# A change to a kernel

A Trainium2 kernel in raw Bass for eight cores. Each change is traced through the code before it is run; then its result is given, and at the end why.

## The inputs

From the reference program:

~~~python
D_MODEL = 2048
BATCH = 8
SEQ = 2048
DEPTH = 2
N_META = 16
MLSTM_W = D_MODEL // 2
CONV_W = D_MODEL - MLSTM_W
MLSTM_HEADS = 4
DV = MLSTM_W // MLSTM_HEADS
DQK = DV // 2
QK_W = MLSTM_HEADS * DQK
CHUNK = 64
CONV_K = 3
D_FF = -(-8 * D_MODEL // (3 * 256)) * 256
GATE_CAP = 15.0
EPS = 1e-6
SPLIT_SIZES = (QK_W, QK_W, MLSTM_W, MLSTM_W, MLSTM_HEADS, MLSTM_HEADS, CONV_W, CONV_W, CONV_W)
D_IN = sum(SPLIT_SIZES)
kernel_name = "hymba_mlstm_shortconv_swiglu"
def setup_inputs(seed: int = 0) -> dict:
    key = jax.random.key(seed)
    ks = jax.random.split(key, 14)
    nrm = lambda k, shape, s: jax.random.normal(k, shape, jnp.float32) * s
    gain = lambda k, shape: 1.0 + 0.02 * jax.random.normal(k, shape, jnp.float32)
    b_i = nrm(ks[4], (DEPTH, MLSTM_HEADS), 0.1)
    b_f = 3.0 + nrm(ks[5], (DEPTH, MLSTM_HEADS), 0.5)
    return {
        "x": nrm(ks[0], (BATCH, SEQ, D_MODEL), 1.0),
        "meta_tokens": nrm(ks[1], (N_META, D_MODEL), 1.0),
        "norm_mix_w": gain(ks[2], (DEPTH, D_MODEL)),
        "w_in": nrm(ks[3], (DEPTH, D_MODEL, D_IN), D_MODEL ** -0.5),
        "b_gates": jnp.concatenate([b_i, b_f], axis=-1),
        "conv_w": nrm(ks[6], (DEPTH, CONV_K, CONV_W), CONV_K ** -0.5),
        "mlstm_norm_w": gain(ks[7], (DEPTH, MLSTM_W)),
        "w_out": nrm(ks[8], (DEPTH, D_MODEL, D_MODEL), D_MODEL ** -0.5),
        "norm_ffn_w": gain(ks[9], (DEPTH, D_MODEL)),
        "w_gate": nrm(ks[10], (DEPTH, D_MODEL, D_FF), D_MODEL ** -0.5),
        "w_up": nrm(ks[11], (DEPTH, D_MODEL, D_FF), D_MODEL ** -0.5),
        "w_down": nrm(ks[12], (DEPTH, D_FF, D_MODEL), D_FF ** -0.5),
        "norm_final_w": gain(ks[13], (D_MODEL,)),
    }
~~~

## The kernel

This version passes the check below.

~~~python
from contextlib import ExitStack
import numpy as np
import concourse.bass as bass
import concourse.mybir as mybir
from concourse.bass_utils import run_bass_kernel_spmd
F32 = mybir.dt.float32
BF16 = mybir.dt.bfloat16
AF = mybir.ActivationFunctionType
ALU = mybir.AluOpType
D = 2048
KC = 16
NH = 4
DQK = 128
DV = 256
DFF = 5632
NX = 1024
NM = 16
T = NX + NM
EPS = 1e-6
GATE_CAP = 15.0
ENGS = ("sync", "scalar", "vector", "gpsimd", "tensor")
C_NMW, C_NFW, C_NFIN, C_MNW, C_CVW, C_BG, NCOLS = 0, 32, 64, 80, 96, 144, 160
FF_BLOCKS = [(0, 15), (15, 15), (30, 14)]
GROUPS = [[(0, 348), (348, 346), (694, 346)], [(0, 512), (512, 512)]]
X_GROUPS = [(NM, 512), (NM + 512, 512)]
SEGS = [0, NM, 348, 512, 528, 694, T]
CHUNKS = [[(0, NM)] + [(NM + 128 * i, 128) for i in range(8)], [(128 * i, 128) for i in range(8)]]
NSLOT = 4
PLANS = [
    [("v", 0), ("qk", 0), ("v", 1), ("qk", 1), ("og", 0), ("conv", 0), ("og", 1), ("qk", 2), ("v", 2), ("og", 2),
     ("conv", 1), ("qk", 3), ("v", 3), ("og", 3), ("conv", 2), ("conv", 3)],
    [("v", 0), ("qk", 0), ("og", 0), ("v", 1), ("qk", 1), ("conv", 0), ("og", 1), ("qk", 2), ("v", 2), ("og", 2),
     ("qk", 3), ("v", 3), ("og", 3), ("conv", 1), ("conv", 2), ("conv", 3)],
]
SLOT_COLS = 256
V0_COLS = SLOT_COLS + 8
class Buf:
    __slots__ = ("name", "w", "rs", "excl")
    def __init__(self, name, excl=False):
        self.name = name
        self.w = None
        self.rs = []
        self.excl = excl
class Op:
    __slots__ = ("eng", "fn", "deps", "dma_key", "signal", "count", "group")
    def __init__(self, eng, fn, dma_key, group):
        self.eng = eng
        self.fn = fn
        self.deps = []
        self.dma_key = dma_key
        self.signal = dma_key is not None
        self.count = None
        self.group = group
class Prog:
    def __init__(self):
        self.ops = {e: [] for e in ENGS}
    def op(self, eng, fn, reads=(), writes=(), dma_key=None, group=None):
        o = Op(eng, fn, dma_key, group)
        deps = {}
        def add(p):
            if p is None:
                return
            if p.eng == "tensor" and eng == "tensor":
                return
            if group is not None and p.group == group:
                return
            deps[id(p)] = p
        for r in reads:
            add(r.w)
            if r.excl:
                for rd in r.rs:
                    if rd.eng != eng:
                        add(rd)
        for w in writes:
            add(w.w)
            for rd in w.rs:
                add(rd)
        for w in writes:
            w.w = o
            w.rs = []
        for r in reads:
            if dma_key is None:
                r.rs = [rd for rd in r.rs if rd.eng != eng or rd.dma_key is not None]
            r.rs.append(o)
        deps.pop(id(o), None)
        o.deps = list(deps.values())
        for p in o.deps:
            p.signal = True
        self.ops[eng].append(o)
        return o
    def dma_keys(self):
        ks = set()
        for e in ENGS:
            for o in self.ops[e]:
                if o.dma_key is not None:
                    ks.add(o.dma_key)
        return sorted(ks)
    def emit(self, sems):
        cnt = {}
        for e in ENGS:
            for o in self.ops[e]:
                if not o.signal:
                    continue
                key = ("dma", o.dma_key) if o.dma_key is not None else ("eng", e)
                cnt[key] = cnt.get(key, 0) + (16 if o.dma_key is not None else 1)
                o.count = (key, cnt[key])
        def run(e):
            def body(engobj):
                seen = {}
                for o in self.ops[e]:
                    need = {}
                    for p in o.deps:
                        k, v = p.count
                        if seen.get(k, 0) >= v:
                            continue
                        if need.get(k, 0) < v:
                            need[k] = v
                    for k, v in need.items():
                        engobj.wait_ge(sems[k], v)
                        seen[k] = v
                    ins = o.fn(engobj)
                    if o.signal:
                        k, v = o.count
                        ins.then_inc(sems[k], 16 if k[0] == "dma" else 1)
            return body
        return {e: run(e) for e in ENGS}
def heads_layout():
    q0, k0, v0, o0, g0, u0, b0, c0 = 0, 512, 1024, 2048, 3072, 3080, 4104, 5128
    def cols_of(base, i, w):
        return np.arange(base + i * w, base + (i + 1) * w)
    def qk(h):
        return np.concatenate([cols_of(q0, h, 128), cols_of(k0, h, 128)])
    def v(h):
        return cols_of(v0, h, 256)
    def og(h):
        return cols_of(o0, h, 256)
    def conv(p):
        a, b = 2 * p, 2 * p + 1
        return [np.concatenate([cols_of(u0, a, 128), cols_of(c0, a, 128)]),
                np.concatenate([cols_of(b0, a, 128), cols_of(u0, b, 128)]),
                np.concatenate([cols_of(c0, b, 128), cols_of(b0, b, 128)])]
    at = {"qk": qk, "v": v, "og": og}
    v0g = np.concatenate([v(0), np.arange(g0, g0 + 8)])
    rest = []
    for kind, i in PLANS[0]:
        if (kind, i) != ("v", 0):
            rest += conv(i) if kind == "conv" else [at[kind](i)]
    return v0g, rest
def build_nc():
    nc = bass.Bass("TRN2", target_bir_lowering=False)
    def din(name, shape):
        return nc.dram_tensor(name, shape, F32, kind="ExternalInput").ap()
    x_d = din("x", [2 * NX, D])
    meta_d = din("meta", [NM, D])
    w_v0_d = din("w_v0", [2, 128, KC * V0_COLS])
    w_in_d = din("w_in", [2, 23, 128, KC * SLOT_COLS])
    w_out_d = din("w_out", [2, 8, 128, KC * SLOT_COLS])
    w_gu_d = din("w_gu", [2, 44, 128, KC * SLOT_COLS])
    w_dn_d = [din(f"w_dn{i}", [2, 8, 128, nb * SLOT_COLS]) for i, (tb, nb) in enumerate(FF_BLOCKS)]
    cols_d = din("cols", [128, NCOLS])
    cst_d = din("cst", [128, 512])
    out_d = nc.dram_tensor("out", [2 * NX, D], F32, kind="ExternalOutput").ap()
    cst_s = [nc.dram_tensor(f"cst_keep{l}", [128, NH * (DV + 1)], F32, kind="Internal").ap() for l in range(2)]
    P = Prog()
    es = ExitStack()
    with es:
        sb = lambda name, shape, dt: es.enter_context(nc.sbuf_tensor(name, shape, dt))
        hT = sb("hT", [128, KC, T], F32)
        hb = sb("hb", [128, KC, T], BF16)
        mx = sb("mx", [128, KC, T], BF16)
        wb = [sb(f"wb{i}", [128, KC * (V0_COLS if i == 0 else SLOT_COLS)], BF16) for i in range(NSLOT)]
        QK_N = 2 * 2 * T
        VT_N = 2 * 9 * (DV + 2)
        qv = sb("qv", [128, QK_N + VT_N], BF16)
        SW = 516
        scr = sb("scr", [128, 3, SW], F32)
        rrow = sb("rrow", [128, T], F32)
        acc = sb("acc", [128, T], F32)
        rcol = sb("rcol", [128, 9], F32)
        ssq = sb("ssq", [128, 9], F32)
        cst = sb("cst_sb", [128, 384], F32)
        cols = sb("cols_sb", [128, NCOLS], F32)
        ident_bf = sb("ident_bf", [128, 128], BF16)
        U_bf = sb("U_bf", [128, 128], BF16)
        eps_col = sb("eps_col", [128, 1], F32)
        one_col = sb("one_col", [128, 1], F32)
        graw = sb("graw", [128, 9, 8], F32)
        gth = sb("gth", [128, 9, 8], F32)
        gli = sb("gli", [128, 9, 4], F32)
        glf = sb("glf", [128, 9, 4], F32)
        gcol = sb("gcol", [128, 9, 4], F32)
        bcol = sb("bcol", [128, 9, 4], F32)
        gres = sb("gres", [128, 9, 4], F32)
        glf3 = sb("glf3", [128, 3, 9, 4], BF16)
        cstate = sb("cstate", [128, NH, DV + 1], F32)
        cbf = sb("cbf", [128, DV + 2], BF16)
        ctail = sb("ctail", [128, 16, 2], F32)
        ebc = sb("ebc", [128, 128], F32)
        tmpm = sb("tmpm", [128, 128], F32)
        atm = sb("atm", [128, 128], F32)
        swt = sb("swt", [128, 128], BF16)
        qtil = sb("qtil", [128, 128], BF16)
        ktil = sb("ktil", [128, 128], BF16)
        hmn = sb("hmn", [128, DV], BF16)
        ep = sb("ep", [128, 8], F32)
        banks = [es.enter_context(nc.psum_tensor(f"bank{i}", [128, 512], F32)) for i in range(8)]
        ident_f = cst[:, 0:128]
        maskneg = cst[:, 128:256]
        ones_f = cst[:, 256:384]
        def grid(name, n, m):
            return [[Buf(f"{name}{i}_{j}") for j in range(m)] for i in range(n)]
        b_hT, b_hb, b_mx = grid("hT", KC, 6), grid("hb", KC, 6), grid("mx", KC, 6)
        b_wb = [Buf(f"wb{i}") for i in range(NSLOT)]
        b_qk, b_vt = [Buf("qk0"), Buf("qk1")], [Buf("vt0"), Buf("vt1")]
        b_scr = [Buf(f"scr{i}") for i in range(3)]
        b_r = [Buf(f"r{g}") for g in range(6)]
        b_acc = [Buf(f"acc{g}") for g in range(6)]
        b_rcol = [Buf(f"rcol{c}") for c in range(9)]
        b_bank = [Buf(f"bank{i}", excl=True) for i in range(8)]
        b_cst, b_cols, b_idb, b_ub, b_eps = Buf("cst"), Buf("cols"), Buf("idb"), Buf("ub"), Buf("eps")
        b_graw, b_gth, b_gli, b_glf, b_gcol, b_bcol, b_gres, b_glf3 = (
            Buf(n) for n in ("graw", "gth", "gli", "glf", "gcol", "bcol", "gres", "glf3"))
        b_cstate = [Buf(f"cst{i}") for i in range(NH)]
        b_keep = [Buf("keep0"), Buf("keep1")]
        b_cbf, b_ctail = Buf("cbf"), [Buf(f"ctail{i}") for i in range(16)]
        b_ebc, b_tmpm, b_atm, b_swt, b_qtil, b_ktil, b_hmn, b_ep = (
            Buf(n) for n in ("ebc", "tmpm", "atm", "swt", "qtil", "ktil", "hmn", "ep"))
        def mm(out, lhsT, rhs, start, stop, reads, writes):
            P.op("tensor", lambda e: e.matmul(out, lhsT=lhsT, rhs=rhs, start=start, stop=stop), reads, writes)
        def tr(out, in_, ident, reads, writes):
            P.op("tensor", lambda e: e.transpose(out, in_, ident), reads, writes)
        def act(out, in_, func, reads, writes, bias=None, scale=None, accum_out=None):
            kw = {}
            if bias is not None:
                kw["bias"] = bias
            if scale is not None:
                kw["scale"] = scale
            if accum_out is not None:
                kw["accum_out"] = accum_out
            P.op("scalar", lambda e: e.activation(out, in_, func, **kw), reads, writes)
        def tt(out, in0, in1, op, reads, writes):
            P.op("vector", lambda e: e.tensor_tensor(out, in0, in1, op), reads, writes)
        def stt(out, in0, scalar, in1, op0, op1, reads, writes):
            P.op("vector", lambda e: e.scalar_tensor_tensor(out, in0, scalar, in1, op0, op1), reads, writes)
        def ts(out, in0, s1, s2, op0, op1, reads, writes):
            if s2 is None:
                P.op("vector", lambda e: e.tensor_scalar(out, in0, s1, None, op0), reads, writes)
            else:
                P.op("vector", lambda e: e.tensor_scalar(out, in0, s1, s2, op0, op1), reads, writes)
        def cp(out, in_, reads, writes, eng="vector"):
            if eng == "scalar":
                act(out, in_, AF.Copy, reads, writes)
            else:
                P.op("vector", lambda e: e.tensor_copy(out, in_), reads, writes)
        def memset(ap, val, writes):
            P.op("vector", lambda e: e.memset(ap, val), (), writes)
        def dma(eng, out, in_, reads, writes, key):
            P.op(eng, lambda e: e.dma_start(out=out, in_=in_), reads, writes, dma_key=key)
        stream = []
        for hf in range(2):
            for l in range(2):
                place, n = {}, 0
                for what in PLANS[0][1:]:
                    place[what] = n
                    n += 3 if what[0] == "conv" else 1
                stream.append((w_v0_d[l], KC * V0_COLS))
                for what in PLANS[l][1:]:
                    for i in range(3 if what[0] == "conv" else 1):
                        stream.append((w_in_d[l, place[what] + i], KC * SLOT_COLS))
                stream += [(w_out_d[l, i], KC * SLOT_COLS) for i in range(8)]
                for bi, (tb, nb) in enumerate(FF_BLOCKS):
                    stream += [(w_gu_d[l, tb + j], KC * SLOT_COLS) for j in range(nb)]
                    stream += [(w_dn_d[bi][l, i], nb * SLOT_COLS) for i in range(8)]
        wst = {"use": 0, "load": 0}
        def wfetch():
            i = wst["load"]
            if i < len(stream):
                s = i % NSLOT
                src, n = stream[i]
                dma("gpsimd", wb[s][:, 0:n], src, (), [b_wb[s]], f"wb{s}")
                wst["load"] = i + 1
        def wuse(width=SLOT_COLS):
            s = wst["use"] % NSLOT
            wst["use"] += 1
            return (lambda k, off, n: wb[s][:, k * width + off:k * width + off + n]), b_wb[s]
        ring = {"i": 0, "set": [0, 1, 2, 3, 4]}
        def next_bank():
            st = ring["set"]
            b = st[ring["i"] % len(st)]
            ring["i"] += 1
            return b
        pend = {"later": [], "steps": None, "credit": 0.0, "rate": 0.0}
        def after(n, fn):
            pend["later"].append([n, fn])
        def run_later(every=False):
            due = []
            for item in pend["later"]:
                item[0] -= 1
                if item[0] <= 0 or every:
                    due.append(item)
            pend["later"] = [i for i in pend["later"] if i not in due]
            for item in due:
                item[1]()
        at = {"og": -1, "qk": -1, "v": -1, "A": -1, "B": -1, "s": 0}
        def step_ready():
            nch, s = len(cur["chunks"]), at["s"]
            if pend["steps"] is None:
                return False
            t0, n = cur["chunks"][(s - 2) % nch]
            ok_c = s < 2 or at["og"] >= len(cur["groups"]) * ((s - 2) // nch) + over(t0, n)[-1]
            ok_b = not 1 <= s <= NH * nch or at["v"] >= (s - 1) // nch
            ok_a = s >= NH * nch or at["qk"] >= s // nch
            return ok_a and ok_b and ok_c
        def run_step():
            if next(pend["steps"], None) is None:
                pend["steps"] = None
            at["s"] += 1
        def steps_until(what, h):
            while at[what] < h:
                assert step_ready()
                run_step()
                pend["credit"] -= 1.0
        def tick(weight=1.0):
            run_later()
            if pend["steps"] is not None:
                pend["credit"] = min(pend["credit"] + pend["rate"] * weight, 3.0)
                while pend["credit"] >= 1.0 and step_ready():
                    pend["credit"] -= 1.0
                    run_step()
        cur = {"hf": 0, "groups": GROUPS[0], "chunks": CHUNKS[0]}
        def segs(t0, n):
            return [i for i in range(len(SEGS) - 1) if t0 < SEGS[i + 1] and SEGS[i] < t0 + n]
        def on(bufs, g):
            return [bufs[i] for i in segs(*cur["groups"][g])]
        def over(t0, n):
            return [g for g, (a, m) in enumerate(cur["groups"]) if t0 < a + m and a < t0 + n]
        def unit(wap, bw, off, src, bsrc, order, g):
            t0, tn = cur["groups"][g]
            b = next_bank()
            for i, k in enumerate(order):
                mm(banks[b][:, 0:tn], wap(k, off, 128), src[:, k, t0:t0 + tn], i == 0, i == len(order) - 1,
                   [bw] + on(bsrc[k], g), [b_bank[b]])
            return b
        ALLK = list(range(KC))
        def norm_row(g):
            t0, tn = cur["groups"][g]
            b = next_bank()
            mm(banks[b][:, 0:tn], ones_f, acc[:, t0:t0 + tn], True, True, [b_cst] + on(b_acc, g), [b_bank[b]])
            act(rrow[:, t0:t0 + tn], banks[b][:, 0:tn], AF.Ln, [b_bank[b], b_eps], on(b_r, g), bias=eps_col[:, 0:1], scale=1.0 / D)
            act(rrow[:, t0:t0 + tn], rrow[:, t0:t0 + tn], AF.Exp, on(b_r, g), on(b_r, g), scale=-0.5)
        def norm_col(g):
            cs = [c for c, (t0, n) in enumerate(cur["chunks"]) if over(t0, n) and over(t0, n)[-1] == g]
            b = next_bank()
            for c in cs:
                t0, n = cur["chunks"][c]
                mm(banks[b][0:n, c:c + 1], acc[:, t0:t0 + n], ones_f[:, 0:1], True, True,
                   [b_cst] + [b_acc[i] for i in segs(t0, n)], [b_bank[b]])
            parts = [[c] for c in cs if cur["chunks"][c][1] < 128] + [[c for c in cs if cur["chunks"][c][1] == 128]]
            for p in parts:
                if not p:
                    continue
                n = cur["chunks"][p[0]][1]
                o, bf = rcol[0:n, p[0]:p[-1] + 1], [b_rcol[c] for c in p]
                act(o, banks[b][0:n, p[0]:p[-1] + 1], AF.Ln, [b_bank[b], b_eps], bf, bias=eps_col[0:n, 0:1], scale=1.0 / D)
                act(o, o, AF.Exp, bf, bf, scale=-0.5)
        def residual(f, g, b, wcol, final):
            t0, tn = cur["groups"][g]
            h = hT[:, f, t0:t0 + tn]
            tt(h, banks[b][:, 0:tn], h, ALU.add, [b_bank[b]], on(b_hT[f], g))
            if wcol is None:
                return
            a = acc[:, t0:t0 + tn]
            if f == 0:
                act(a, h, AF.Square, on(b_hT[f], g), on(b_acc, g))
            else:
                si = (f * len(cur["groups"]) + g) % 3
                sq = scr[:, si, 0:tn]
                act(sq, h, AF.Square, on(b_hT[f], g), [b_scr[si]])
                tt(a, a, sq, ALU.add, [b_scr[si]], on(b_acc, g))
            w = cols[:, wcol + f:wcol + f + 1]
            if final:
                act(h, h, AF.Copy, [b_cols], on(b_hT[f], g), scale=w)
            else:
                act(hb[:, f, t0:t0 + tn], h, AF.Copy, [b_cols] + on(b_hT[f], g), on(b_hb[f], g), scale=w)
        def stage(j):
            return mx[:, 4 * j:4 * j + 4, :].rearrange("p a b -> p (a b)").bitcast(F32), [b for k in range(4 * j, 4 * j + 4) for b in b_mx[k]]
        def qv_stage(j):
            return qv[:, 4096 * j:4096 * (j + 1)].bitcast(F32), b_qk + b_vt
        def fetch_x(hf, c, st, bst, key):
            t0, n = CHUNKS[hf][c]
            if hf == 0 and c == 0:
                src = meta_d[:, :]
            else:
                r0 = hf * NX + 128 * (c - (1 if hf == 0 else 0))
                src = x_d[r0:r0 + 128, :]
            dma("gpsimd" if hf == 0 else "sync", st[0:n, 0:D], src, (), bst, key)
        def load_tile(c, st, bst, wcol):
            t0, n = cur["chunks"][c]
            gs = segs(t0, n)
            junk = scr[:, :, :].rearrange("p a b -> p (a b)").bitcast(BF16)
            act(junk[0:n, 0:D], st[0:n, 0:D], AF.Square, bst, b_scr + [b_rcol[c]], accum_out=ssq[0:n, c:c + 1])
            o = rcol[0:n, c:c + 1]
            act(o, ssq[0:n, c:c + 1], AF.Ln, [b_rcol[c], b_eps], [b_rcol[c]], bias=eps_col[0:n, 0:1], scale=1.0 / D)
            act(o, o, AF.Exp, [b_rcol[c]], [b_rcol[c]], scale=-0.5)
            for kq in range(4):
                b = next_bank()
                for j in range(4):
                    k = 4 * kq + j
                    tr(banks[b][:, n * j:n * j + n], st[0:n, 128 * k:128 * k + 128], ident_f[0:n, 0:n],
                       bst + [b_cst], [b_bank[b]])
                pv = banks[b][:, 0:4 * n].rearrange("p (a b) -> p a b", a=4)
                ks = range(4 * kq, 4 * kq + 4)
                cp(hT[:, 4 * kq:4 * kq + 4, t0:t0 + n], pv, [b_bank[b]], [b_hT[k][g] for k in ks for g in gs],
                   eng="scalar" if kq % 2 else "vector")
                wv = cols[:, wcol + 4 * kq:wcol + 4 * kq + 4].unsqueeze(2).broadcast_to([128, 4, n])
                tt(hb[:, 4 * kq:4 * kq + 4, t0:t0 + n], pv, wv, ALU.mult, [b_bank[b], b_cols],
                   [b_hb[k][g] for k in ks for g in gs])
            if c > 0:
                row_of(c - 1)
        def row_of(c):
            t0, n = cur["chunks"][c]
            gs = segs(t0, n)
            b = next_bank()
            tr(banks[b][:, 0:n], rcol[0:n, c:c + 1].broadcast_to([n, 128]), ident_f[0:n, 0:n], [b_rcol[c], b_cst], [b_bank[b]])
            cp(rrow[:, t0:t0 + n], banks[b][:, 0:n], [b_bank[b]], [b_r[g] for g in gs])
        def store_tile(hf, groups, i, st, bst, key):
            c = i + (1 if hf == 0 else 0)
            t0, n = CHUNKS[hf][c]
            gs = segs(t0, n)
            for kq in range(4):
                b = next_bank()
                for j in range(4):
                    k = 4 * kq + j
                    tr(banks[b][:, 128 * j:128 * j + 128], hT[:, k, t0:t0 + 128], ident_f,
                       [b_hT[k][g] for g in gs] + [b_cst], [b_bank[b]])
                o = st[:, 512 * kq:512 * kq + 512]
                if kq % 2:
                    act(o, banks[b][:, :], AF.Copy, [b_bank[b], b_rcol[c]], bst, scale=rcol[:, c:c + 1])
                else:
                    ts(o, banks[b][:, :], rcol[:, c:c + 1], None, ALU.mult, None, [b_bank[b], b_rcol[c]], bst)
            r0 = hf * NX + 128 * i
            dma("sync", out_d[r0:r0 + 128, :], st[:, 0:D], bst, (), key)
        qk_v = qv[:, 0:QK_N].rearrange("p (h s t) -> p h s t", h=2, s=2)
        vt = qv[:, QK_N:QK_N + VT_N].rearrange("p (h c d) -> p h c d", h=2, c=9)
        def v_unit(h, wap, bw, width, c, l):
            par = h % 2
            steps_until("B", h - 2)
            if c == len(cur["chunks"]) - 1:
                at["v"] = h
            t0, n = cur["chunks"][c]
            gs = segs(t0, n)
            b = next_bank()
            for k in range(KC):
                mm(banks[b][0:n, 0:width], hb[:, k, t0:t0 + n], wap(k, 0, width), k == 0, k == KC - 1,
                   [b_hb[k][g] for g in gs] + [bw], [b_bank[b]])
            act(vt[0:n, par, c, 0:DV], banks[b][0:n, 0:DV], AF.Copy, [b_bank[b], b_rcol[c]], [b_vt[par]],
                scale=rcol[0:n, c:c + 1])
            if width > SLOT_COLS:
                stt(graw[0:n, c, :], banks[b][0:n, DV:DV + 8], rcol[0:n, c:c + 1], cols[0:n, C_BG + 8 * l:C_BG + 8 * l + 8],
                    ALU.mult, ALU.add, [b_bank[b], b_rcol[c], b_cols], [b_graw])
            tick(0.75)
        def qk_units(h, wap, bw, g):
            par = h % 2
            steps_until("A", h - 2)
            if g == len(cur["groups"]) - 1:
                at["qk"] = h
            t0, tn = cur["groups"][g]
            b = unit(wap, bw, 0, hb, b_hb, ALLK, g)
            stt(qk_v[:, par, 0, t0:t0 + tn], banks[b][:, 0:tn], DQK ** -0.5, rrow[:, t0:t0 + tn], ALU.mult, ALU.mult,
                [b_bank[b]] + on(b_r, g), [b_qk[par]])
            tick()
            b = unit(wap, bw, 128, hb, b_hb, ALLK, g)
            tt(qk_v[:, par, 1, t0:t0 + tn], banks[b][:, 0:tn], rrow[:, t0:t0 + tn], ALU.mult, [b_bank[b]] + on(b_r, g), [b_qk[par]])
            tick()
        def og_slot(h):
            wap, bw = wuse()
            for g, (t0, tn) in enumerate(cur["groups"]):
                for j in range(2):
                    b = unit(wap, bw, 128 * j, hb, b_hb, ALLK, g)
                    s = scr[:, 2 - j, 0:tn]
                    tt(s, banks[b][:, 0:tn], rrow[:, t0:t0 + tn], ALU.mult, [b_bank[b]] + on(b_r, g), [b_scr[2 - j]])
                    if j == 1:
                        for jj in range(2):
                            act(mx[:, 2 * h + jj, t0:t0 + tn], scr[:, 2 - jj, 0:tn], AF.Sigmoid, [b_scr[2 - jj]], on(b_mx[2 * h + jj], g))
                        at["og"] = len(cur["groups"]) * h + g
                    tick()
            wfetch()
        def conv_pair(l, hf, p):
            ws = [wuse()]
            for cc in range(2):
                c = 2 * p + cc
                ws.append(wuse())
                at = [(0, 0), (0, 128), (1, 0)] if cc == 0 else [(1, 128), (2, 0), (2, 128)]
                (u_s, u_o), (c_s, c_o), (b_s, b_o) = at
                wc = [cols[:, C_CVW + l * 24 + j * 8 + c:C_CVW + l * 24 + j * 8 + c + 1] for j in range(3)]
                for g, (t0, tn) in enumerate(cur["groups"]):
                    ai = g % 2
                    a, bA = scr[:, ai, :], b_scr[ai]
                    cb, bC = scr[:, 2, 0:tn], b_scr[2]
                    r2, r1 = acc[:, t0:t0 + tn], rrow[:, t0:t0 + tn]
                    b = unit(ws[u_s][0], ws[u_s][1], u_o, hb, b_hb, ALLK, g)
                    if g > 0:
                        pn = cur["groups"][g - 1][1]
                        cp(a[:, 0:2], scr[:, 1 - ai, pn:pn + 2], [b_scr[1 - ai]], [bA])
                    elif hf == 0:
                        memset(a[:, 0:2], 0.0, [bA])
                    else:
                        cp(a[:, 0:2], ctail[:, l * 8 + c, :], [b_ctail[l * 8 + c]], [bA])
                    tt(a[:, 2:2 + tn], banks[b][:, 0:tn], r2, ALU.mult, [b_bank[b]] + on(b_acc, g), [bA])
                    tick()
                    b = unit(ws[c_s][0], ws[c_s][1], c_o, hb, b_hb, ALLK, g)
                    tt(a[:, 2:2 + tn], banks[b][:, 0:tn], a[:, 2:2 + tn], ALU.mult, [b_bank[b]], [bA])
                    tick()
                    b = unit(ws[b_s][0], ws[b_s][1], b_o, hb, b_hb, ALLK, g)
                    ts(cb, a[:, 2:2 + tn], wc[2], None, ALU.mult, None, [bA, b_cols], [bC])
                    stt(cb, a[:, 1:1 + tn], wc[1], cb, ALU.mult, ALU.add, [bA, b_cols], [bC])
                    stt(cb, a[:, 0:tn], wc[0], cb, ALU.mult, ALU.add, [bA, b_cols], [bC])
                    if hf == 0 and g == len(cur["groups"]) - 1:
                        cp(ctail[:, l * 8 + c, :], a[:, tn:tn + 2], [bA], [b_ctail[l * 8 + c]])
                    tt(cb, cb, r1, ALU.mult, on(b_r, g), [bC])
                    tt(mx[:, 8 + c, t0:t0 + tn], banks[b][:, 0:tn], cb, ALU.mult, [b_bank[b], bC], on(b_mx[8 + c], g))
                    tick()
                if cc == 0:
                    wfetch()
            wfetch()
            wfetch()
        def gates_chain():
            act(gth[:, :, :], graw[:, :, :], AF.Tanh, [b_graw], [b_gth], scale=1.0 / GATE_CAP)
            ts(gli[:, :, :], gth[:, :, 0:4], GATE_CAP, None, ALU.mult, None, [b_gth], [b_gli])
            act(glf[:, :, :], gth[:, :, 4:8], AF.Exp, [b_gth], [b_glf], scale=-GATE_CAP)
            act(glf[:, :, :], glf[:, :, :], AF.Ln, [b_glf, b_eps], [b_glf], bias=one_col[:, 0:1])
            ts(glf[:, :, :], glf[:, :, :], -1.0, None, ALU.mult, None, [b_glf], [b_glf])
            ts(glf3[:, 0, :, :], glf[:, :, :], 1.0, None, ALU.mult, None, [b_glf], [b_glf3])
            tt(gres[:, :, :], glf[:, :, :], glf3[:, 0, :, :], ALU.subtract, [b_glf, b_glf3], [b_gres])
            ts(glf3[:, 1, :, :], gres[:, :, :], 1.0, None, ALU.mult, None, [b_gres], [b_glf3])
            tt(gres[:, :, :], gres[:, :, :], glf3[:, 1, :, :], ALU.subtract, [b_glf3], [b_gres])
            ts(glf3[:, 2, :, :], gres[:, :, :], 1.0, None, ALU.mult, None, [b_gres], [b_glf3])
        def gates_sum():
            b = next_bank()
            for c, (t0, n) in enumerate(cur["chunks"]):
                for i3 in range(3):
                    mm(banks[b][0:n, 4 * c:4 * c + 4], U_bf[0:n, 0:n], glf3[0:n, i3, c, :], i3 == 0, i3 == 2,
                       [b_ub, b_glf3], [b_bank[b]])
            nch = len(cur["chunks"])
            c0 = 0
            if cur["chunks"][0][1] < 128:
                n = cur["chunks"][0][1]
                cp(bcol[0:n, 0, :], banks[b][0:n, 0:4], [b_bank[b]], [b_bcol])
                c0 = 1
            cp(bcol[:, c0:nch, :], banks[b][:, 4 * c0:4 * nch].rearrange("p (a b) -> p a b", b=4), [b_bank[b]], [b_bcol])
            tt(gcol[:, 0:nch, :], gli[:, 0:nch, :], bcol[:, 0:nch, :], ALU.subtract, [b_gli, b_bcol], [b_gcol])
        def mlstm_steps(l, hf):
            MBA, MBN, MBC = 5, 6, 7
            bA, bN, bC = b_bank[MBA], b_bank[MBN], b_bank[MBC]
            Bbc_r = banks[MBA][:, 0:128]
            kps_r = banks[MBA][:, 128:192].bitcast(BF16)
            ST_r = banks[MBA][:, 256:384]
            hmT_r = [banks[MBA][:, 384 + 64 * j:448 + 64 * j].bitcast(BF16) for j in range(2)]
            num_r = banks[MBN]
            dC_r = banks[MBC]
            chunks, groups = cur["chunks"], cur["groups"]
            todo = [(h, c) for h in range(NH) for c in range(len(chunks))]
            ns = len(todo)
            if hf > 0:
                cp(cbf[:, 0:DV + 1], cstate[:, 0, :], [b_cstate[0]], [b_cbf], eng="scalar")
            for s in range(ns + 2):
                hasC, hasB, hasA = 0 <= s - 2 < ns, 0 <= s - 1 < ns, s < ns
                if hasB:
                    hB, cB = todo[s - 1]
                    if cB == len(chunks) - 1:
                        at["B"] = hB
                    nB = chunks[cB][1]
                    pB = hB % 2
                    firstB = (hf == 0 and cB == 0)
                    vB = vt[0:nB, pB, cB, 0:DV + 1]
                    if not firstB:
                        mm(num_r[0:nB, 0:DV + 1], qtil[:, 0:nB], cbf[:, 0:DV + 1], True, False, [b_qtil, b_cbf], [bN])
                    mm(num_r[0:nB, 0:DV + 1], swt[0:nB, 0:nB], vB, firstB, True, [b_swt, b_vt[pB]], [bN])
                    mm(dC_r[:, 0:DV + 1], ktil[0:nB, :], vB, True, True, [b_ktil, b_vt[pB]], [bC])
                if hasA:
                    hA, cA = todo[s]
                    if cA == len(chunks) - 1:
                        at["A"] = hA
                    tA, nA = chunks[cA]
                    pA = hA % 2
                    firstA = (hf == 0 and cA == 0)
                    qA, kA = qk_v[:, pA, 0, tA:tA + nA], qk_v[:, pA, 1, tA:tA + nA]
                    tr(Bbc_r[:, 0:nA], bcol[0:nA, cA, hA:hA + 1].broadcast_to([nA, 128]), ident_f[0:nA, 0:nA], [b_bcol, b_cst], [bA])
                    mm(ST_r[0:nA, 0:nA], kA, qA, True, True, [b_qk[pA]], [bA])
                    tr(kps_r[0:nA, :], kA, ident_bf[:, :], [b_qk[pA], b_idb], [bA])
                if hasC:
                    hC, cC = todo[s - 2]
                    tC, nC = chunks[cC]
                    gC = segs(tC, nC)
                    for j in range(2):
                        tr(hmT_r[j][:, 0:nC], hmn[0:nC, 128 * j:128 * j + 128], ident_bf[0:nC, 0:nC], [b_hmn, b_idb], [bA])
                if hasA:
                    stt(tmpm[0:nA, 0:nA], Bbc_r[0:nA, 0:nA], gcol[0:nA, cA, hA:hA + 1], maskneg[0:nA, 0:nA], ALU.add, ALU.add,
                        [bA, b_gcol, b_cst], [b_tmpm])
                if hasB:
                    cst_h = cstate[:, hB, :]
                    if firstB:
                        cp(cst_h, dC_r[:, 0:DV + 1], [bC], [b_cstate[hB]])
                    else:
                        stt(cst_h, cst_h, ebc[:, nB - 1:nB], dC_r[:, 0:DV + 1], ALU.mult, ALU.add, [b_ebc, bC], [b_cstate[hB]])
                if hasA:
                    act(atm[0:nA, 0:nA], tmpm[0:nA, 0:nA], AF.Exp, [b_tmpm], [b_atm])
                    act(ebc[:, 0:nA], Bbc_r[:, 0:nA], AF.Exp, [bA], [b_ebc])
                    tt(swt[0:nA, 0:nA], ST_r[0:nA, 0:nA], atm[0:nA, 0:nA], ALU.mult, [bA, b_atm], [b_swt])
                    ts(ktil[0:nA, :], kps_r[0:nA, :], atm[0:nA, nA - 1:nA], None, ALU.mult, None, [bA, b_atm], [b_ktil])
                if hasB:
                    n = nB
                    act(ep[0:n, 1:2], num_r[0:n, DV:DV + 1], AF.Square, [bN], [b_ep])
                    act(hmn[0:n, :], num_r[0:n, 0:DV], AF.Square, [bN], [b_hmn, b_ep], accum_out=ep[0:n, 0:1])
                    if cB + 1 < len(chunks):
                        cp(cbf[:, 0:DV + 1], cst_h, [b_cstate[hB]], [b_cbf], eng="scalar")
                    elif hf > 0 and hB + 1 < NH:
                        cp(cbf[:, 0:DV + 1], cstate[:, hB + 1, :], [b_cstate[hB + 1]], [b_cbf], eng="scalar")
                if hasC:
                    nw = C_MNW + l * 8 + 2 * hC
                    for j in range(2):
                        o = mx[:, 2 * hC + j, tC:tC + nC]
                        stt(o, hmT_r[j][:, 0:nC], cols[:, nw + j:nw + j + 1], o, ALU.mult, ALU.mult,
                            [bA, b_cols], [b_mx[2 * hC + j][g] for g in gC])
                if hasB:
                    ts(ep[0:n, 2:3], ep[0:n, 1:2], 1.0, EPS, ALU.max, ALU.mult, [b_ep], [b_ep])
                if hasA and not firstA:
                    tt(qtil[:, 0:nA], qA, ebc[:, 0:nA], ALU.mult, [b_qk[pA], b_ebc], [b_qtil])
                if hasB:
                    act(ep[0:n, 4:5], ep[0:n, 0:1], AF.Ln, [b_ep], [b_ep], scale=1.0 / DV, bias=ep[0:n, 2:3])
                    act(ep[0:n, 5:6], ep[0:n, 4:5], AF.Exp, [b_ep], [b_ep], scale=-0.5)
                    act(hmn[0:n, :], num_r[0:n, 0:DV], AF.Copy, [bN, b_ep], [b_hmn], scale=ep[0:n, 5:6])
                yield s
        def square_rows():
            for g, (t0, tn) in enumerate(cur["groups"]):
                r1 = rrow[:, t0:t0 + tn]
                tt(acc[:, t0:t0 + tn], r1, r1, ALU.mult, on(b_r, g), on(b_acc, g))
        def heads_phase(l, hf, loader):
            chunks, groups = cur["chunks"], cur["groups"]
            at.update({"og": -1, "qk": -1, "v": -1, "A": -1, "B": -1, "s": 0})
            n_units = 20 * 2 * len(groups)
            pend["rate"] = (len(chunks) * NH + 2) / (n_units * 0.93)
            if loader is not None:
                v0, qk0, v1, qk1 = wuse(V0_COLS), wuse(), wuse(), wuse()
                nch = len(chunks)
                lag0, lag1 = (1, 3) if hf == 0 else (2, 2)
                done = 0
                for i in range(nch + lag1):
                    if i < nch:
                        loader(i)
                        if i == 1:
                            memset(vt[:, :, :, DV:DV + 1], 1.0, b_vt)
                    if i == nch:
                        row_of(nch - 1)
                    if 0 <= i - lag0 < nch:
                        v_unit(0, v0[0], v0[1], V0_COLS, i - lag0, l)
                    c = i - lag1
                    if c < 0:
                        continue
                    v_unit(1, v1[0], v1[1], SLOT_COLS, c, l)
                    if c == nch - 1:
                        wfetch()
                        gates_chain()
                        after(3, gates_sum)
                    while done < len(groups) and sum(groups[done]) <= sum(chunks[c]):
                        qk_units(0, qk0[0], qk0[1], done)
                        if done == len(groups) - 1:
                            wfetch()
                            wfetch()
                        qk_units(1, qk1[0], qk1[1], done)
                        done += 1
                wfetch()
                run_later(True)
                square_rows()
                ring["set"] = [0, 1, 2, 3, 4]
                pend["steps"] = mlstm_steps(l, hf)
            else:
                memset(vt[:, :, :, DV:DV + 1], 1.0, b_vt)
                w = wuse(V0_COLS)
                for c in range(len(chunks)):
                    v_unit(0, w[0], w[1], V0_COLS, c, l)
                wfetch()
                gates_chain()
                after(3, gates_sum)
                w = wuse()
                for g in range(len(groups)):
                    qk_units(0, w[0], w[1], g)
                wfetch()
                run_later(True)
                square_rows()
                pend["steps"] = mlstm_steps(l, hf)
                pend["rate"] *= 40 / 44.0
            def qk_slot(h):
                w = wuse()
                for g in range(len(groups)):
                    qk_units(h, w[0], w[1], g)
                wfetch()
            def v_slot(h):
                w = wuse()
                for c in range(len(chunks)):
                    v_unit(h, w[0], w[1], SLOT_COLS, c, l)
                wfetch()
            do = {"qk": qk_slot, "v": v_slot, "og": og_slot, "conv": lambda i: conv_pair(l, hf, i)}
            for kind, i in PLANS[l][4 if loader is not None else 2:]:
                do[kind](i)
            while pend["steps"] is not None:
                run_step()
            pend["credit"] = 0.0
        MIXK = list(range(8, KC)) + list(range(8))
        def outproj_phase(l):
            ng = len(cur["groups"])
            for s in range(8):
                wap, bw = wuse()
                for ft in range(2):
                    f = 2 * s + ft
                    for g in range(ng):
                        b = unit(wap, bw, 128 * ft, mx, b_mx, MIXK, g)
                        residual(f, g, b, C_NFW + 16 * l, False)
                        if f == KC - 1:
                            after(2, lambda g=g: norm_row(g))
                        tick()
                wfetch()
        def ffn_phase(l, nxt):
            groups = cur["groups"]
            ng = len(groups)
            wcol, final, finish = nxt
            ring["set"] = list(range(8))
            si = 0
            for bi, (tb, nb) in enumerate(FF_BLOCKS):
                for j in range(nb):
                    wap, bw = wuse()
                    for g, (t0, tn) in enumerate(groups):
                        s, bS = scr[:, si, 0:tn], b_scr[si]
                        si = (si + 1) % 3
                        r1 = rrow[:, t0:t0 + tn]
                        b = unit(wap, bw, 0, hb, b_hb, ALLK, g)
                        tick()
                        tt(s, banks[b][:, 0:tn], r1, ALU.mult, [b_bank[b]] + on(b_r, g), [bS])
                        act(s, s, AF.Silu, [bS], [bS])
                        b = unit(wap, bw, 128, hb, b_hb, ALLK, g)
                        tick()
                        tt(s, banks[b][:, 0:tn], s, ALU.mult, [b_bank[b]], [bS])
                        tt(mx[:, j, t0:t0 + tn], s, r1, ALU.mult, [bS] + on(b_r, g), on(b_mx[j], g))
                    wfetch()
                last = bi == len(FF_BLOCKS) - 1
                for sl in range(8):
                    wap, bw = wuse()
                    for ft in range(2):
                        f = 2 * sl + ft
                        for g in range(ng):
                            b = unit(wap, bw, 128 * ft, mx, b_mx, list(range(nb)), g)
                            residual(f, g, b, wcol if last else None, final)
                            if last and f == KC - 1:
                                after(2, lambda g=g: finish(g))
                            tick()
                    wfetch()
        dma("sync", cst[:, :], cst_d[:, 0:384], (), [b_cst], "c_cst")
        dma("sync", cols[:, :], cols_d[:, :], (), [b_cols], "c_cols")
        for c in range(4):
            st, bst = stage(c)
            fetch_x(0, c, st, bst, f"sg{c}")
            if c in (1, 3):
                wfetch()
        dma("gpsimd", ident_bf[:, :], cst_d[:, 0:128], (), [b_idb], "c_idb")
        dma("gpsimd", U_bf[:, :], cst_d[:, 384:512], (), [b_ub], "c_ub")
        memset(bcol[:, :, :], 0.0, [b_bcol])
        memset(eps_col[:, :], EPS, [b_eps])
        memset(one_col[:, :], 1.0, [b_eps])
        memset(graw[:, :, :], 0.0, [b_graw])
        def both(g):
            norm_row(g)
            norm_col(g)
        for hf in range(2):
            groups0, chunks0 = GROUPS[hf - 1], CHUNKS[hf - 1]
            cur["hf"], cur["groups"], cur["chunks"] = hf, GROUPS[hf], CHUNKS[hf]
            def loader(c, hf=hf):
                if hf == 0:
                    st, bst = stage(c % 4)
                    load_tile(c, st, bst, C_NMW)
                    if c + 4 < len(CHUNKS[0]):
                        fetch_x(0, c + 4, st, bst, f"sg{c % 4}")
                    if c in (3, 4):
                        wfetch()
                    return
                so, bso = stage(2 + c % 2)
                store_tile(0, GROUPS[0], c, so, bso, f"so{c % 2}")
                if c < 2:
                    st, bst = qv_stage(c)
                else:
                    st, bst = stage(c % 2)
                load_tile(c, st, bst, C_NMW)
                if c == 0:
                    for i in (2, 3):
                        st, bst = stage(i % 2)
                        fetch_x(1, i, st, bst, f"st{i % 2}")
                elif c >= 2 and c + 2 < len(CHUNKS[1]):
                    fetch_x(1, c + 2, st, bst, f"st{c % 2}")
            for l in range(2):
                if hf == 1:
                    dma("sync", cstate[:, :, :].rearrange("p a b -> p (a b)"), cst_s[l][:, :], [b_keep[l]], b_cstate, "ckl")
                if l == 0:
                    ring["set"] = list(range(8))
                heads_phase(l, hf, loader if l == 0 else None)
                if hf == 0:
                    dma("sync", cst_s[l][:, :], cstate[:, :, :].rearrange("p a b -> p (a b)"), b_cstate, [b_keep[l]], "cks")
                if hf == 0 and l == 1:
                    for c in range(2):
                        st, bst = qv_stage(c)
                        fetch_x(1, c, st, bst, f"qs{c}")
                if hf == 0 and l == 1:
                    cur["groups"] = X_GROUPS
                outproj_phase(l)
                if l == 0:
                    ffn_phase(l, (C_NMW + 16, False, both))
                else:
                    ffn_phase(l, (C_NFIN, True, norm_col))
                if l == 0:
                    ring["set"] = [0, 1, 2, 3, 4]
            run_later(True)
        for i in range(8):
            so, bso = stage(i % 4)
            store_tile(1, GROUPS[1], i, so, bso, f"se{i % 4}")
        b_fin = [Buf("fin_act"), Buf("fin_dve")]
        act(ep[0:1, 6:7], one_col[0:1, 0:1], AF.Copy, [b_eps], [b_fin[0]])
        memset(ep[0:1, 7:8], 0.0, [b_fin[1]])
        ends = [b for j in range(4) for b in stage(j)[1]]
        P.op("sync", lambda e: None, b_fin + b_wb + b_bank, ends)
        sems = {}
        for e in ENGS:
            sems[("eng", e)] = es.enter_context(nc.semaphore(f"s_{e}"))
        for k in P.dma_keys():
            sems[("dma", k)] = es.enter_context(nc.semaphore(f"d_{k}"))
        bodies = P.emit(sems)
        with nc.Block() as block:
            block.sync(bodies["sync"])
            block.scalar(bodies["scalar"])
            block.vector(bodies["vector"])
            block.gpsimd(bodies["gpsimd"])
            block.tensor(bodies["tensor"])
    return nc
def host_tables(norm_mix_w, norm_ffn_w, norm_final_w, mlstm_norm_w, conv_w, b_gates):
    cols = np.zeros((128, NCOLS), np.float32)
    for l in range(2):
        cols[:, C_NMW + 16 * l:C_NMW + 16 * l + 16] = np.asarray(norm_mix_w[l], np.float32).reshape(16, 128).T
        cols[:, C_NFW + 16 * l:C_NFW + 16 * l + 16] = np.asarray(norm_ffn_w[l], np.float32).reshape(16, 128).T
        cols[:, C_MNW + 8 * l:C_MNW + 8 * l + 8] = np.asarray(mlstm_norm_w[l], np.float32).reshape(8, 128).T
        for j in range(3):
            cols[:, C_CVW + 24 * l + 8 * j:C_CVW + 24 * l + 8 * j + 8] = np.asarray(conv_w[l, j], np.float32).reshape(8, 128).T
        cols[:, C_BG + 8 * l:C_BG + 8 * l + 8] = np.broadcast_to(np.asarray(b_gates[l], np.float32)[None, :], (128, 8))
    cols[:, C_NFIN:C_NFIN + 16] = np.asarray(norm_final_w, np.float32).reshape(16, 128).T
    cst = np.zeros((128, 512), np.float32)
    s = np.arange(128)[:, None]
    t = np.arange(128)[None, :]
    cst[:, 0:128] = np.eye(128, dtype=np.float32)
    cst[:, 128:256] = np.where(s <= t, 0.0, -30000.0).astype(np.float32)
    cst[:, 256:384] = 1.0
    cst[:, 384:512] = (s <= t).astype(np.float32)
    return cols, cst
def slots_of(w, kn):
    n = w.shape[1] // SLOT_COLS
    return np.ascontiguousarray(w.reshape(kn, 128, n, SLOT_COLS).transpose(2, 1, 0, 3).reshape(n, 128, kn * SLOT_COLS))
def weight_layout(w_in, w_out, w_gate, w_up, w_down):
    v0g, rest = heads_layout()
    order = np.concatenate(rest)
    gu = np.stack([np.asarray(w_gate, np.float32).reshape(2, D, 44, 128), np.asarray(w_up, np.float32).reshape(2, D, 44, 128)], axis=3)
    gu = gu.reshape(2, D, 44 * SLOT_COLS)
    w = {
        "w_v0": np.ascontiguousarray(np.stack([w_in[l][:, v0g].reshape(KC, 128, V0_COLS).transpose(1, 0, 2).reshape(128, -1) for l in range(2)])),
        "w_in": np.stack([slots_of(w_in[l][:, order], KC) for l in range(2)]),
        "w_out": np.stack([slots_of(w_out[l], KC) for l in range(2)]),
        "w_gu": np.stack([slots_of(gu[l], KC) for l in range(2)]),
    }
    for i, (tb, nb) in enumerate(FF_BLOCKS):
        w[f"w_dn{i}"] = np.stack([slots_of(w_down[l][128 * tb:128 * (tb + nb)], nb) for l in range(2)])
    return w
_NC_CACHE = {}
def kernel(x, meta_tokens, norm_mix_w, w_in, b_gates, conv_w, mlstm_norm_w, w_out,
           norm_ffn_w, w_gate, w_up, w_down, norm_final_w):
    x = np.asarray(x, np.float32)
    cols, cst = host_tables(np.asarray(norm_mix_w), np.asarray(norm_ffn_w), np.asarray(norm_final_w),
                            np.asarray(mlstm_norm_w), np.asarray(conv_w), np.asarray(b_gates))
    if "nc" not in _NC_CACHE:
        _NC_CACHE["nc"] = build_nc()
    nc = _NC_CACHE["nc"]
    shared = weight_layout(np.asarray(w_in, np.float32), np.asarray(w_out, np.float32), w_gate, w_up,
                           np.asarray(w_down, np.float32))
    shared.update({"meta": np.ascontiguousarray(np.asarray(meta_tokens, np.float32)), "cols": cols, "cst": cst})
    in_maps = [dict(shared, x=np.ascontiguousarray(x[b])) for b in range(8)]
    res = run_bass_kernel_spmd(nc, in_maps, core_ids=list(range(8)))
    return np.stack([np.asarray(r["out"], np.float32) for r in res.results], axis=0)
~~~

## The check

Each version is built for the chip and then run in the instruction-level simulator with its race detector on. The run must end, and the outputs must be finite and agree with the reference within bounds. A version can fail by a data race, a semaphore race, a deadlock, NaN or inf, wrong values, a read of memory that it has not written, or a refusal by the build. The simulator fills memory that was never written with NaN and refuses most reads of bytes that still belong to an earlier tile. The race detector takes semaphore waits and drains, with what follows from them, as order. Queue order serves between TensorE's matmuls and transposes, except in the row-tile case below; on another engine it does not order a compute instruction's write after an earlier compute instruction's read, whatever the distance. It also counts as data races, when nothing orders them, two engines on one PSUM bank and 32-partition quadrant, reads included; two matmuls from different row tiles of one tiling mode into one bank and quadrant; and two Pool instructions in which different Q7 cores both read or both write the same 16 partitions, the cores being counted from each operand's start partition. A wait on an engine's compute instruction covers its earlier compute instructions. Most reads of SBUF or PSUM bytes last written under another tensor's name are refused, padding included.

## Change 1, to the kernel above

~~~diff
--- before.py
+++ after.py
@@ -393,7 +393,7 @@
             else:
                 r0 = hf * NX + 128 * (c - (1 if hf == 0 else 0))
                 src = x_d[r0:r0 + 128, :]
-            dma("gpsimd" if hf == 0 else "sync", st[0:n, 0:D], src, (), bst, key)
+            dma("sync", st[0:n, 0:D], src, (), bst, key)
         def load_tile(c, st, bst, wcol):
             t0, n = cur["chunks"][c]
             gs = segs(t0, n)
@@ -779,7 +779,7 @@
                     load_tile(c, st, bst, C_NMW)
                     if c + 4 < len(CHUNKS[0]):
                         fetch_x(0, c + 4, st, bst, f"sg{c % 4}")
-                    if c in (3, 4):
+                    if c in (4, 5):
                         wfetch()
                     return
                 so, bso = stage(2 + c % 2)
~~~

### Trace

1. Hunk one: in `fetch_x`, the first-half load of `x`/`meta` into `st` moves from the gpsimd queue to sync; it touches the stage views of `mx` and keys `sg0`..`sg3`. Hunk two: in `loader` for `hf == 0`, the two `wfetch()` calls move from tiles 3, 4 to tiles 4, 5; it touches `wst["load"]`, `wb[2]`, `wb[3]` and keys `wb2`, `wb3`.

2. Hunk one, legality. Source `x_d` or `meta_d` is F32, and `stage(j)` ends in `.bitcast(F32)`, so there is no cast. The Trainium skill's DMA page ties casts to the gpsimd path only, and a plain copy may be issued from sync. The weight loads, which do cast F32 to BF16, stay on gpsimd. Legal.

3. Hunk one, semaphores. Can two engines now increment one `sg` key? `emit` counts per key in the order of `ENGS`. All nine first-half fetches (0..3 in the prologue, 4..8 in `loader`) go through `fetch_x` with `hf == 0`, so all are on sync. Each key is incremented by one engine: `sg0` reaches 16, 32, 48 for tiles 0, 4, 8. Tile 4's DMA writes `bst`, whose last writer is tile 0's DMA and whose readers are the Square and the transposes of tile 0, so it waits for them; two increments of `sg0` are never in flight together.

4. Hunk one, deadlock. Sync's list is `cst`, `cols`, tiles 0..3, then tiles 4..8, then `cks`. Tile 4 waits for scalar and tensor work on tile 0, which needs only tile 0, `cst`, `cols` and earlier memsets. Nothing on that path needs a later sync entry. No cycle appears.

5. Hunk two: which stream entry lands where? The stream starts with `w_v0_d[0]`, then `PLANS[0][1:]`: qk0, v1, qk1. `s = i % NSLOT`, so v0→`wb[0]`, qk0→`wb[1]`, v1→`wb[2]`, qk1→`wb[3]`. The prologue calls `wfetch()` at `c in (1, 3)`: loads 0 and 1 only. `wb[2]` therefore has no writer until the first `loader` fetch.

6. Uses: `v0, qk0, v1, qk1 = wuse(V0_COLS), wuse(), wuse(), wuse()` binds slots 0, 1, 2, 3 without loading anything. With `hf == 0`, `lag0, lag1 = (1, 3)`.
 i=0: loader(0) only; c=-3, continue.
 i=1: loader(1), `v_unit(0)` on chunk 0 from `wb[0]`, loaded.
 i=2: loader(2), chunk 1 of head 0; c=-1, continue.
 i=3: loader(3), chunk 2 of head 0, then c=0 and `v_unit(1, v1[0], v1[1], SLOT_COLS, 0, l)`.
 Does anything load `wb[2]` by then? loader(3) formerly did; now `if c in (4, 5)` is false at 3. The load is recorded in loader(4), at i=4.

7. Following the read: `v_unit` at i=3 runs `steps_until("B", -1)`, nothing, then 16 matmuls with rhs `wap(k, 0, 256)` from `wb[2]` into 16 rows of a bank. In `op`, `add(r.w)` for `b_wb[2]` finds `w` None, so no wait is made. The DMA at i=4 writes `b_wb[2]` and picks up those matmuls in `w.rs`, so it waits for them. Thus the order is firm: the matmul reads first, the load comes after. No schedule can fill `wb[2]` in time, and no data race arises there; the bytes are simply unwritten.

8. Nothing earlier writes that tensor: `wb[2]` has its own `sbuf_tensor` and only `wfetch` writes it. The result would reach `vt[0:16, 1, 0, 0:256]` for head 1's meta chunk and be NaN downstream.

9. `wb[3]`: first group is 348 wide; `sum(chunks[c])` is 16, 144, 272, 400 for c=0..3, so `qk_units(1, ...)` first runs at i=6. Its load is recorded at i=5. That one closes. From i=4 on, v1 reads wait for load 2, so only chunk 0 is hit. The later `wfetch` calls keep the same count and order.

10. Weighing: the move to sync holds. The moved `wfetch` leaves v1's first use one iteration before its load, certain on every schedule. The matmul's read of never-written `wb[2]` comes before any NaN in an output, so the forecast is a refused or flagged unwritten read, with NaN as the alternative label for the same fault.

Verdict before the run: it reads memory that it has not written, or goes out of bounds (chance of passing: 3 in 100).

### Result

The version read memory that it had not written, or went out of bounds.

~~~text
RuntimeError: Attempt to read data for sbuf tensor wb2 (id: 11) accessed memory that's uninitialized
~~~

## Trying a fix

Steps 6 to 8 already found this fault: tensor `wb2` in the message is `wb[2]`, slot 2, read by head 1's `v_unit` at i=3, while `if c in (4, 5):` records load 2 only at i=4. Load 2 must return to tile 3; load 3 may stay at tile 5.

~~~diff
--- before.py
+++ after.py
@@ -780,5 +780,5 @@
                     if c + 4 < len(CHUNKS[0]):
                         fetch_x(0, c + 4, st, bst, f"sg{c % 4}")
-                    if c in (4, 5):
+                    if c in (3, 5):
                         wfetch()
                     return
~~~

With `(3, 5)`, `loader(3)` records load 2 before `v_unit` reads `wb[2]` at i=3, so the matmuls wait for key `wb2`. Load 3 is recorded at i=5, and `wb[3]` is first read at i=6, when 400 covers 348. The calls stay two, so slots and later loads keep their numbers. The remaining risk is a hidden fault of the move to sync; each `sg` key has one issuing engine and a reused stage waits for its readers. Chance of passing: 95 in 100.

The patched version passed the check.

The run confirms that the patch cures the fault: the move to sync and load 3's delay pass together, neither having been tested alone, and the patched version was not run on a chip. It gives up load 2's delay. "Load 2 must return to tile 3" is too strict: an earlier place, such as a third `wfetch()` in the prologue, would also precede the first use by the code.

## Why change 1 failed

A ring slot's load has to be recorded before the first use of what it loads: for a read of a weight slot `op` makes a wait only from `r.w`, and for a `Buf` that nothing has written that is None. `wuse()` binds a slot and loads nothing. Before the change, the `wfetch()` in loader(3) ran just ahead of `v_unit` in the same iteration. By the code's order a chip would also multiply by whatever the slot held, so the result would be wrong there too (not run).

The trace in hindsight. The forecast was right, and its cause is the one reported. Steps 5 to 7 decided it, and the message settles which slot was at fault. One detail of step 7 is off: `op` drops earlier reads by the same engine from `r.rs`, so the load at i=4 finds only the last of the 16 matmuls there; waiting for that one covers the others, so the order it states holds. Step 9's sums hold, and the patched version relies on them for the load that it leaves at tile 5. The doubts about the move to sync in steps 2 to 4 are settled as far as a simulator goes, since the patched version keeps that move and passes.

To carry over. When a weight prefetch is moved later in a software pipeline, list for each ring slot the iteration of each load and of the first use of what it loads, because dependency tracking follows the recorded order: a read that finds no earlier writer gets no wait, and one that finds only the slot's previous load waits for that and reads the old weights.
